# A change to a kernel

A Trainium2 kernel in raw Bass. Each change is traced through the code before it is run; then its result is given, and at the end why.

## The inputs

From the reference program:

~~~python
D_MODEL = 1024
BATCH = 1
SEQ = 1024
DEPTH = 2
DEC_BATCH = 8
DEC_SEQ = 8
PAST_LEN = 8192
PAGE_SIZE = 128
N_AB_LAYERS = (DEPTH + 1) // 2
N_CD_LAYERS = DEPTH // 2
D_A = D_MODEL // 2
CONV_A = 3
N_HEADS_B = 8
NOPE_DIM = 64
ROPE_DIM = 32
V_DIM = 64
Q_RANK = 384
KV_RANK = 256
ROPE_THETA = 10000.0
Q_BLOCK = 128
D_C = D_MODEL // 2
CONV_C = 31
D_D = D_MODEL // 2
G_D = 8
CHUNK = 128
D_FF = ((8 * D_MODEL // 3 + 255) // 256) * 256
D_IN_AB = 3 * D_A + Q_RANK + KV_RANK + ROPE_DIM
D_MIX_AB = D_A + N_HEADS_B * V_DIM
D_IN_CD = 2 * D_C + 2 * D_D
D_MIX_CD = D_C + D_D
EPS = 1e-6
NEG_INF = -1e30
SCALE_B = (NOPE_DIM + ROPE_DIM) ** -0.5
kernel_name = 'hybrid_shortconv_mla_conformer_gmlp_step'
~~~

The reference program's inputs, by name, type and shape:

~~~text
x_prompt: float32 [1, 1024, 1024]
x_sample: float32 [8, 8, 1024]
cache_ckv: float32 [1, 640, 128, 256]
cache_kpe: float32 [1, 640, 128, 32]
state_conv_a: float32 [1, 8, 2, 512]
state_conv_c: float32 [1, 8, 30, 512]
page_table: int32 [8, 64]
c_prompt: float32 [1, 1024]
c_sample: float32 [8, 1024]
w_mod: float32 [2, 1024, 6144]
b_mod: float32 [2, 6144]
norm_mix_pre: float32 [2, 1024]
norm_mix_post: float32 [2, 1024]
norm_ffn_pre: float32 [2, 1024]
norm_ffn_post: float32 [2, 1024]
w_in_ab: float32 [1, 1024, 2208]
conv_a_w: float32 [1, 3, 512]
q_norm: float32 [1, 384]
w_q_up: float32 [1, 384, 768]
kv_norm: float32 [1, 256]
w_kv_up: float32 [1, 256, 1024]
w_out_ab: float32 [1, 1024, 1024]
w_in_cd: float32 [1, 1024, 2048]
conv_c_w: float32 [1, 31, 512]
conv_c_b: float32 [1, 512]
ln_c_g: float32 [1, 512]
ln_c_b: float32 [1, 512]
ln_v_g: float32 [1, 512]
ln_v_b: float32 [1, 512]
w_spatial: float32 [1, 8, 128, 128]
b_spatial: float32 [1, 8, 128]
w_out_cd: float32 [1, 1024, 1024]
w_ffn_gate: float32 [2, 1024, 2816]
w_ffn_up: float32 [2, 1024, 2816]
w_ffn_down: float32 [2, 2816, 1024]
~~~

## The kernel

This version passes the check below. Parts that the changes do not touch are left out, as marked.

~~~python
from contextlib import ExitStack
import numpy as np
import concourse.bass as bass
from concourse import mybir
ALU = mybir.AluOpType
ACT = mybir.ActivationFunctionType
AX = mybir.AxisListType
F32 = mybir.dt.float32
F32R = mybir.dt.float32r
I32 = mybir.dt.int32
ds = bass.ds
P = 128
D = 1024
KD = D // P
NPR = 1024
NB, NT = 8, 8
NSA = NB * NT
T = NPR + NSA
Q = T // 4
DA = 512
KA = DA // P
NH, NOPE, ROPE, VD = 8, 64, 32, 64
QR, KR = 384, 256
QH = NOPE + ROPE
PAGE, NPG, PAST = 128, 64, 8192
CONVA, CONVC = 3, 31
# ... lines 27 to 31 left out
DIN_AB = 3 * DA + QR + KR + ROPE
DIN_CD = 4 * DA
EPS = 1e-6
SCALE = float(QH) ** -0.5
# ... lines 36 to 47 left out
M_SHM, M_SCM, M_GM, M_SHF, M_SCF, M_GF = 0, 8, 16, 24, 32, 40
NM = 48
# ... lines 50 to 125 left out
def sum_quarters(pe, c, bank, sq, start, stop):
    for q in range(4):
        ins = pe.matmul(c.ps[32 * q:32 * q + 32, bank, 0:Q], c.ones[:, 0:32], sq[:, q * Q:(q + 1) * Q],
# ... lines 129 to 135 left out
class Stream:
# ... lines 137 to 167 left out
    def products(self, pe, u, turn, n, HS, m=P):
# ... lines 169 to 171 left out
def three_pass(pe, ps, bank, w, HS, K, col, m, k0=0, k1=None):
# ... lines 173 to 213 left out
def stage_tail(c, HS, l, w_out, spill, nxt, out, ring, split, w_ahead):
# ... lines 215 to 221 left out
    with Stage(nc) as cm:
# ... lines 223 to 247 left out
        sig_done, gated, hid_hi, hid_lo, y_set, f_squared, f_taken, turned, o_copied = sems(
            nc, cm, "sig_done", "gated", "hid_hi", "hid_lo", "y_set", "f_squared", "f_taken", "turned", "o_copied")
# ... lines 250 to 267 left out
        def qs(q):
            return slice(q * Q, (q + 1) * Q)
# ... lines 270 to 384 left out
        def _(pe):
# ... lines 386 to 394 left out
            def product(n, b, t, slot, q):
                free(n)
                pe.wait_ge(w_lo, t + 1)
                wt = slots[slot].rearrange("p a (k n) -> p a k n", k=KD)
                for k in range(KD):
                    for j, (a, e) in enumerate(((0, 0), (0, 1), (1, 0))):
                        ins = pe.matmul(bank(b), wt[:, a, k, :], HS[:, e, k, qs(q)], start=(k == 0 and j == 0),
                                        stop=(k == KD - 1 and j == 2))
                ins.then_inc(computed, 1)
# ... lines 404 to 410 left out
            def sum_y(q):
# ... lines 412 to 414 left out
                pe.matmul(c.ps[:, 6, 0:Q], c.ones[:, :], y_sum(q), start=True, stop=True).then_inc(y_summed, 1)
            def sum_x(p, q):
# ... lines 417 to 420 left out
                pe.matmul(c.ps[:, 7, 0:Q], c.ones[:, :], x_sum[:, 0:Q], start=True, stop=True).then_inc(x_summed, 1)
            def add_f(q, d):
# ... lines 423 to 425 left out
                pe.matmul(c.ps[:, 6, 0:Q], c.ones[:, :], sqa[d % 2][:, :], start=(d == 0), stop=(d == KD - 1)
                          ).then_inc(f_taken, 1)
            for q in range(4):
                for d in range(KD):
# ... lines 430 to 435 left out
                    product(U.mix(d, q), U.mix(d, q), d, d, q)
            for q in range(4):
                for t in range(4):
# ... lines 439 to 444 left out
                    product(U.first(t, q), U.first(t, q), KD + t, early_slot(KD + t), q)
            with pe.Fori(1, NGRP - 1) as i:
                for q in range(4):
                    product(U.gate(i, 0, q), U.gate(0, 0, q), group_tile(i, 0), 0, q)
# ... lines 449 to 453 left out
                for q in range(4):
                    product(U.up(i, 0, q), U.up(0, 0, q), group_tile(i, 3), 3, q)
                for q in range(4):
                    product(U.gate(i, 1, q), U.gate(0, 1, q), group_tile(i, 4), 4, q)
                for q in range(4):
                    product(U.up(i, 1, q), U.up(0, 1, q), group_tile(i, 5), 5, q)
            def final(q):
                for t, pos in enumerate((0, 3, 4, 5)):
                    product(U.final(t, q), U.final(t, q), group_tile(NGRP - 1, pos), pos, q)
# ... lines 463 to 513 left out
        def _(act):
            def to_hi(t, slot, u, turn, done):
                if done is not None:
                    act.wait_ge(computed, done)
                act.wait_ge(w_in[u], 16 * turn + 16)
                act.activation(slots[slot][:, 0, :], raw[u][:, :], ACT.Copy).then_inc(w_hi, 1)
            def early_hi(t):
                to_hi(t, early_slot(t), early_raw[t], early_turn[t], U.mix(early_slot(t), 3) + 1 if t >= KD else None)
            def empty(d, q):
# ... lines 523 to 533 left out
                act.activation(dst, bank(n), ACT.Square, scale=D ** -0.5).then_inc(y_squared, 1)
                g = c.mod[:, NM * l + M_GM + d, 0:1]
                if q < 3:
                    act.activation(Y[:, d, qs(q)], bank(n), ACT.Copy, scale=g).then_inc(freed_act, 1)
                else:
                    act.activation(Y[:, d, 3 * Q:NPR], bank(n)[:, 0:QP], ACT.Copy, scale=g)
                    act.activation(Y[:, d, NPR:T], bank(n)[:, QP:Q], ACT.Copy).then_inc(freed_act, 1)
            def square_x(p, q, i):
# ... lines 542 to 558 left out
                act.activation(two(dst), Y[:, 2 * i:2 * i + 2, qs(q)], ACT.Square, scale=D ** -0.5).then_inc(x_squared, 1)
            def root_y(p, q):
# ... lines 561 to 567 left out
                act.activation(rs[0][:, :], c.ps[:, 6, 0:Q], ACT.Sqrt, bias=c.eps[:, 0:1]).then_inc(y_root, 1)
            def root_x(p, q):
# ... lines 570 to 575 left out
                act.activation(rs[1][:, :], c.ps[:, 7, 0:Q], ACT.Sqrt, bias=c.eps[:, 0:1]).then_inc(x_root, 1)
            def high(q, k):
                n = Q if q < 3 else QP
                act.wait_ge(h_made, 8 * q + k + 1)
                act.activation(HS[:, 0, k, q * Q:q * Q + n], h_first[k % 2][:, 0:n], ACT.Identity,
                               bias=c.mod[:, NM * l + M_SHF + k, 0:1]).then_inc(h_hi, 1)
            def scaled_high(q, k):
# ... lines 583 to 586 left out
                t, bias, scale = h_next[k % 4][:, 0:n], c.mod[:, m + shift + k, 0:1], c.mod[:, m + part + k, 0:1]
                act.activation(HS[:, 0, k, q * Q:q * Q + n], t, ACT.Identity, bias=bias, scale=scale)
                act.activation(t, t, ACT.Identity, bias=bias, scale=scale).then_inc(h_hi, 1)
# ... lines 590 to 644 left out
            def to_hi_group(i, pos, done):
                to_hi(None, pos, pos % 2, i * 3 + (1 + pos // 2), done)
# ... lines 647 to 693 left out
            def square_f(q, d):
                n = 8 * q + d
                act.wait_ge(y_set, n + 1)
                if n >= 2:
                    act.wait_ge(f_taken, n - 1)
                act.activation(sqa[d % 2][:, :], Y[:, d, qs(q)], ACT.Square, scale=D ** -0.5).then_inc(f_squared, 1)
# ... lines 700 to 716 left out
            for f in range(2):
                to_hi(None, 1 + f, f, T_LAST // 2 - 2, U.SEAM)
# ... lines 719 to 732 left out
            def next_high(k):
                layer, part, shift = nxt
                act.wait_ge(h_made, 32 + 24 + k + 1)
                act.activation(HS[:, 0, k, 3 * Q:NPR], h_next[k % 4][:, 0:QP], ACT.Identity,
                               bias=c.mod[:, NM * layer + shift + k, 0:1]).then_inc(h_hi, 1)
# ... lines 738 to 763 left out
        def _(pool):
            def to_lo(t, slot, u):
                pool.wait_ge(w_hi, t + 1)
                pool.tensor_tensor(slots[slot][:, 1, :], raw[u][:, :], slots[slot][:, 0, :].bitcast(F32), ALU.subtract
                                   ).then_inc(w_lo, 1)
            def early_lo(t):
                to_lo(t, early_slot(t), early_raw[t])
# ... lines 771 to 818 left out
            with pool.Fori(1, NGRP) as i:
                for pos in range(6):
                    to_lo(group_tile(i, pos), pos, pos % 2)
            for f in range(2):
                to_lo(T_LAST + f, 1 + f, f)
# ... lines 824 to 839 left out
        def _(dve):
# ... lines 841 to 845 left out
            def gate_samples(p, part):
# ... lines 847 to 849 left out
                else:
                    dve.wait_ge(y_set, 32)
# ... lines 852 to 1020 left out
            def finish(d, q):
                n = U.close(d, q)
                dve.wait_ge(computed, n + 1)
                dve.tensor_tensor(Y[:, d, qs(q)], Y[:, d, qs(q)], bank(n), ALU.add).then_inc(y_set, 1)
                dve.wait_ge(y_set, 8 * q + d + 1)
# ... lines 1026 to 1128 left out
def stage_begin(c, X, spill, x_spilled):
    nc = c.nc
    with Stage(nc) as cm:
# ... lines 1132 to 1134 left out
        san = tile(nc, cm, "state_a_nat", [16, DA])
        scn = tile(nc, cm, "state_c_nat", [120, 2, DA])
# ... lines 1137 to 1199 left out
        def _(pool):
            pool.memset(c.ones[:, :], 1.0).then_inc(ones_set, 1)
            pool.memset(c.eps[:, :], EPS).then_inc(ones_set, 1)
# ... lines 1203 to 1208 left out
        def _(act):
# ... lines 1210 to 1215 left out
            for t in range(XT + 1):
# ... lines 1217 to 1221 left out
                act.activation(square[0:n, :], src, ACT.Square, scale=D ** -0.5, accum_out=r[0:n, t:t + 1]
# ... lines 1223 to 1225 left out
            act.activation(r[:, 0:XT], r[:, 0:XT], ACT.Sqrt, bias=c.eps[:, 0:1]).then_inc(rooted, 1)
            act.activation(r[0:NSA, XT:XT + 1], r[0:NSA, XT:XT + 1], ACT.Sqrt, bias=c.eps[0:NSA, 0:1]).then_inc(rooted, 1)
# ... lines 1228 to 1243 left out
        def _(pe):
# ... lines 1245 to 1286 left out
            for t in range(XT + 1):
                n = held(t)
                ins = pe.matmul(c.ps[:, t // 4, (t % 4) * P:(t % 4) * P + n], c.ones[0:n, :], c.x_scale[0:n, t * P:t * P + n],
# ... lines 1290 to 1350 left out
def front_column(t):
# ... lines 1352 to 1354 left out
    return {"cq": 3 * DA, "ckv": 3 * DA + QR, "go": 0, "gi": DA, "xa": 2 * DA}[kind] + s * P
def stage_front(c, HS, ya, cq, ckv, kq, tab, ctok, spill, x_spilled):
# ... lines 1357 to 1363 left out
    NTL = NPR // P + 1
# ... lines 1365 to 1372 left out
    token_at = {34 + 2 * t: t for t in range(NTL)}
# ... lines 1374 to 1377 left out
    with Stage(nc) as cm:
# ... lines 1379 to 1383 left out
        last = tile(nc, cm, "z_last", [P, KA, 18])
        last_t = tile(nc, cm, "z_last_t", [18, DA])
# ... lines 1386 to 1405 left out
        def qs(q):
            return slice(q * Q, (q + 1) * Q)
# ... lines 1408 to 1417 left out
        def _(sp):
# ... lines 1419 to 1430 left out
            def store_tokens(t):
                sp.wait_ge(tok_copied, 2 * t + 2)
                if t < NTL - 1:
# ... lines 1434 to 1461 left out
        def _(pe):
            def product(n):
                t, q = units[n]
                if n >= NBK:
                    wait_free(pe, n - NBK)
                if t >= 2:
                    pe.wait_ge(w_lo, t - 1)
                if n < 16:
                    pe.wait_ge(h_lo, 8 * (q + 1) + (1 if q == 3 else 0))
                wt = w[t % NSL][:, :, :].rearrange("p a (k n) -> p a k n", k=KD)
                for k in range(KD):
                    for j, (a, e) in enumerate(((0, 0), (0, 1), (1, 0))):
                        ins = pe.matmul(bank(n), wt[:, a, k, :], HS[:, e, k, qs(q)], start=(k == 0 and j == 0),
                                        stop=(k == KD - 1 and j == 2))
                ins.then_inc(computed, 1)
            def sum_squares(j):
# ... lines 1478 to 1484 left out
                pe.matmul(c.ps[:, 5, 0:Q], c.ones[:, :], ss[j // 4][:, qs(q)], start=True, stop=True).then_inc(summed, 1)
# ... lines 1486 to 1492 left out
            def turn_tokens(t):
                n = P if t < NTL - 1 else NSA
# ... lines 1495 to 1516 left out
            for n in range(N + 2):
# ... lines 1518 to 1527 left out
                if n < N:
                    product(n)
            pe.wait_ge(last_set, KA)
            pe.wait_ge(tok_copied, 2 * NTL)
            for k in range(KA):
                ins = pe.transpose(c.ps[0:18, 5, k * P:(k + 1) * P], last[:, k, :], c.ident)
            ins.then_inc(last_turned, 1)
        @block.scalar
        def _(act):
            def first_high(k):
                act.wait_ge(h_made, k + 1)
                act.activation(HS[:, 0, k, 0:Q], hr[k % 4], ACT.Identity, bias=c.mod[:, M_SHM + k, 0:1]).then_inc(h_hi, 1)
            def high(q, k):
                n = Q if q < 3 else QP
                act.wait_ge(h_made, 8 * q + k + 1)
                t, bias, scale = hr[k % 4][:, 0:n], c.mod[:, M_SHM + k, 0:1], c.mod[:, M_SCM + k, 0:1]
                act.activation(HS[:, 0, k, q * Q:q * Q + n], t, ACT.Identity, bias=bias, scale=scale)
                act.activation(t, t, ACT.Identity, bias=bias, scale=scale).then_inc(h_hi, 1)
            def to_hi(t):
                if t >= 4:
                    act.wait_ge(computed, hi_after[t] + 1)
                act.wait_ge(w_in[t % 2], 16 * (t // 2 - 1) + 16)
                act.activation(w[t % NSL][:, 0, :], raw[t % 2][:, :], ACT.Copy).then_inc(w_hi, 1)
            def empty(n):
# ... lines 1552 to 1554 left out
                if kind in ("cq", "ckv"):
# ... lines 1556 to 1565 left out
                    act.activation(dst, bank(n), ACT.Square, scale=width ** -0.5).then_inc(squared, 1)
# ... lines 1567 to 1578 left out
            def root(j):
                act.wait_ge(summed, j + 1)
                act.activation(ss[j // 4][:, qs(j % 4)], c.ps[:, 5, 0:Q], ACT.Sqrt, bias=c.eps[:, 0:1]).then_inc(rooted, 1)
# ... lines 1582 to 1586 left out
            def copy_tokens(t):
                n = P if t < NTL - 1 else NSA
# ... lines 1589 to 1591 left out
                dst = ct[t % 2][:, :] if t < NTL - 1 else ctok[:, :]
# ... lines 1593 to 1596 left out
            to_hi(2)
            to_hi(3)
            act.wait_ge(x_spilled, 16)
            for n in range(N + 2):
                if n in sum_at:
                    root(sum_at[n])
# ... lines 1603 to 1606 left out
                if n < N:
# ... lines 1608 to 1616 left out
                    for t in range(4, NFT):
                        if hi_after[t] == n:
                            to_hi(t)
        @block.gpsimd
        def _(pool):
# ... lines 1622 to 1626 left out
            def to_lo(t):
                pool.wait_ge(w_hi, t - 1)
                pool.tensor_tensor(w[t % NSL][:, 1, :], raw[t % 2][:, :], w[t % NSL][:, 0, :].bitcast(F32), ALU.subtract
                                   ).then_inc(w_lo, 1)
            def add(n):
                t, q = units[n]
                m = square_slot(n)
                pool.wait_ge(squared, sum(FRONT[u][0] in ("cq", "ckv") for u, _ in units[:n + 1]))
                if m >= 1:
                    pool.wait_ge(added, m)
                acc = ss[t == 4][:, qs(q)]
                pool.tensor_tensor(acc, acc, sq[m % 2], ALU.add).then_inc(added, 1)
            to_lo(2)
            to_lo(3)
            for n in range(N):
# ... lines 1642 to 1647 left out
                for t in range(4, NFT):
                    if hi_after[t] == n:
                        to_lo(t)
        @block.vector
        def _(dve):
# ... lines 1653 to 1698 left out
            def conv(j):
# ... lines 1700 to 1708 left out
                dve.tensor_copy(last[:, j, 0:2], z[:, NPR - 2:NPR])
                step(dve.tensor_copy(last[:, j, 2:18].rearrange("p (b k) -> p b k", k=2), zs[:, :, 8:10]))
# ... lines 1711 to 1774 left out
            dve.tensor_copy(last_t[:, :], c.ps[0:18, 5, 0:DA]).then_inc(last_out, 1)
def stage_attention(c, cq, ckv, kq, tab, yb, qlat, qpe):
    nc = c.nc
    NQ = NPR // P
    NU = NH * NQ
    NP2 = NU // 2
    with Stage(nc) as cm:
# ... lines 1782 to 1809 left out
        for u in range(NU):
# ... lines 1811 to 1820 left out
        def _(pe):
# ... lines 1822 to 1906 left out
            for u in range(NU + 2):
                if u + 2 < NU:
                    scores(u + 2)
                if 1 <= u <= NU:
# ... lines 1911 to 1914 left out
        def _(act):
# ... lines 1916 to 1926 left out
            def exp(u):
# ... lines 1928 to 1933 left out
                act.activation(pr[u % 3][:, 0:n], sc[u % 2][:, 0:n], ACT.Exp, bias=st[u % 4][:, 1:2], scale=SCALE,
# ... lines 1935 to 1946 left out
            for u in range(NU + 3):
                if u < NU:
                    exp(u)
                if 2 <= u < NU + 2:
# ... lines 1951 to 1954 left out
        def _(dve):
# ... lines 1956 to 1979 left out
            def maxes(u):
# ... lines 1981 to 1991 left out
                dve.tensor_scalar(s[:, 1:2], s[:, 0:1], -SCALE, None, ALU.mult).then_inc(biased, 1)
# ... lines 1993 to 2002 left out
            for u in range(NU):
                invert(u)
                if u + 2 < NU:
                    maxes(u + 2)
        @block.gpsimd
        def _(pool):
# ... lines 2009 to 2019 left out
            for u in range(NU):
# ... lines 2021 to 2024 left out
def stage_paged(c, ckv, kq, ctok, qlat, qpe, yb, ring, w_next):
# ... lines 2026 to 2031 left out
    with Stage(nc) as cm:
# ... lines 2033 to 2062 left out
        S_ = c.ps[:, 4:6, 0:W // 2]
# ... lines 2064 to 2098 left out
        def _(pe):
# ... lines 2100 to 2123 left out
            def scores(g):
# ... lines 2125 to 2129 left out
                def latent(k):
                    for r in range(2):
                        for e in range(2):
                            last = pe.matmul(S_[64 * e:64 * e + 64, r, :],
                                             qlat[:, k, 2 * i + e, :, :].rearrange("p h t -> p (h t)"),
                                             cT[u][:, e, k, r * 2 * P:(r + 1) * 2 * P], start=(k == 0), stop=(k == 1))
                    return last
# ... lines 2137 to 2206 left out
        def _(act):
# ... lines 2208 to 2221 left out
            def exps(g):
# ... lines 2223 to 2225 left out
                act.activation(mx[u][:, 2:3], prev, ACT.Exp, bias=mx[u][:, 1:2], scale=SCALE)
                if g >= 2:
                    act.wait_ge(pt_turned, g - 1)
                act.activation(pr[u][:, :].rearrange("p (r n) -> p r n", r=2), S_, ACT.Exp, bias=mx[u][:, 1:2], scale=SCALE,
                               accum_out=mx[u][:, 3:4]).then_inc(exped, 1)
            act.wait_ge(own_step, 3)
            for i in range(NPAIR):
                act.activation(own_p[:, i, :], own[:, i * NSA:(i + 1) * NSA], ACT.Exp, bias=own_b[:, i:i + 1],
                               scale=SCALE, accum_out=ls[:, i:i + 1]).then_inc(own_exped, 1)
# ... lines 2235 to 2248 left out
        def _(dve):
# ... lines 2250 to 2255 left out
            def maxes(g):
# ... lines 2257 to 2263 left out
                dve.tensor_scalar(mx[u][:, 1:2], mx[u][:, 0:1], -SCALE, None, ALU.mult).then_inc(biased, 1)
# ... lines 2265 to 2285 left out
            step(dve.tensor_scalar(own_b[:, :], own_m[:, :], -SCALE, None, ALU.mult))
# ... lines 2287 to 2318 left out
CD_ORDER = (2, 3, 0, 1)
CD_TILES = [(kind, j) for j in range(KA) for kind in ("g", "a")] + [("v", s) for s in CD_SLOT] + [("u", s) for s in CD_SLOT]
CD_COLUMN = {"a": 0, "g": DA, "u": 2 * DA, "v": 3 * DA}
NTL = NPR // P + 1
TOKENS = [NTL - 1] + list(range(NTL - 1))
CD_UNITS = ([(kind, 0, q) for q in range(4) for kind in ("g", "a")]
            + [(kind, j, q) for j in range(1, KA) for kind in ("g", "a") for q in range(4)]
            + [("v", t, 0) for t in TOKENS] + [("s", t, 0) for t in TOKENS]
            + [("u", s, q) for q in CD_ORDER for s in ((0, 3, 2, 1) if q != CD_ORDER[3] else (0, 1, 3, 2))])
CD_AT = {u: n for n, u in enumerate(CD_UNITS)}
TAPS_P = (10, 11, 12, 13)
TAPS_V = tuple(CONVC - n for n in TAPS_P)
def stage_cd(c, HS, ring, w_next):
# ... lines 2332 to 2336 left out
    NV, NU = CD_AT["v", TOKENS[0], 0], CD_AT["u", 0, CD_ORDER[0]]
    NS = CD_AT["s", TOKENS[0], 0]
# ... lines 2339 to 2342 left out
    steps = [(0, d, h) for h in range(2) for d in range(TAPS_V[0])]
    steps += [(j, d, h) for j in (1, 2) for d in range(TAPS_V[j]) for h in range(2)]
    steps += [(3, d, h) for h in (1, 0) for d in range(TAPS_V[3])]
    products = [(0, i, h) for h in (0, 1) for i in range(TAPS_P[0])]
    products += [(j, i, None) for j in (1, 2) for i in range(TAPS_P[j])]
    products += [(3, i, h) for h in (1, 0) for i in range(TAPS_P[3])]
    steps_of = [2 * sum(TAPS_V[:j]) for j in range(KA + 1)]
    steps_mid = steps_of[3] + TAPS_V[3]
    adds_before = [sum(i > 0 for _, i, _ in products[:m]) for m in range(len(products) + 1)]
    adds_mid = adds_before[len(products) - TAPS_P[3]]
    adds_all = adds_before[-1]
    raw, wall = ring
    rows = {t: P if t < NTL - 1 else NSA for t in range(NTL)}
    def last_use(t):
        kind, j = CD_TILES[t]
        return NS - 1 if kind == "v" else at[kind, j, CD_ORDER[3] if kind == "u" else 3]
    hi_after = {t: last_use(t - 4) for t in range(4, len(CD_TILES) + 1)}
    hi_after[len(CD_TILES) + 1] = last_use(len(CD_TILES) - 1)
    hi_slot = {t: hi_after[t] if t < 12 else NS for t in range(4, len(CD_TILES))}
    def slot(t):
        return CD_SLOT[t % 4] if t < len(CD_TILES) else t - len(CD_TILES)
    def last_u(i):
        return NU + KA * i + KA - 1
    def steps_by(n):
        if n < 16:
            return max(0, min(steps_of[1], 4 * (n - 3)))
        if n < NV:
            return steps_of[1] + (steps_of[3] - 17 - steps_of[1]) * (n - 15) // 16
# ... lines 2371 to 2377 stand in the diff
        last = len(products) - 2 * TAPS_P[3]
# ... lines 2379 to 2385 stand in the diff
        j, i, h = products[m]
        d = TAPS_V[j] + i
        return d, HALF if h == 1 else d, HALF if h == 0 else NPR
    def windows_by(n):
        j = min(KA - 1, n // 8 - 1)
        return CONVC * j + min(CONVC, (7 if j == KA - 1 else 6) * (n - 8 * j - 7)) if n >= 8 else 0
    with Stage(nc) as cm:
        vn = tile(nc, cm, "v_tok", [P, NTL, DA])
        wmT = tile(nc, cm, "w_sp_t", [P, GD, P])
        wms = tile(nc, cm, "w_sp_s", [NSA, GD, NSA])
        bias = tile(nc, cm, "b_sp", [P, KA, P])
        zl = tile(nc, cm, "glu_3", [P, T])
        pacc = [tile(nc, cm, f"conv_part{u}", [P, T]) for u in range(2)]
        prod = [tile(nc, cm, f"tap_product{u}", [P, T]) for u in range(2)]
        zs = tile(nc, cm, "glu_hist_s", [P, NB, H0 + NT])
        last = tile(nc, cm, "glu_last", [P, KA, H0 + NSA])
        last_t = tile(nc, cm, "glu_last_t", [H0 + NSA, DA])
        stats = tile(nc, cm, "stats", [P, NTL, 6])
        mv = tile(nc, cm, "mean_var", [P, NTL, 2])
        rstd, nmr = mv[:, :, 1], mv[:, :, 0]
        Y = c.Y
        z = [Y[:, KA + j, :] for j in range(3)] + [zl[:, :]]
        gb = Y[0:NSA, KD - 1, 0:2 * DA].rearrange("p (a d) -> p a d", a=2)
        vs = Y[0:NSA, KD - 1, 0:DA]
        wn = vn[:, 0:2, :].rearrange("p t (g s) -> p (t g) s", s=P)
        window = vn[:, 4:8, :].rearrange("p t d -> p (t d)")[:, 0:NSA * CONVC].rearrange("p (b t k) -> p b t k", b=NB, t=NT)
        ysum = pacc[0]
        w_in = sems(nc, cm, "w_in0", "w_in1")
        (w_hi, w_lo, computed, freed_act, freed_dve, conv_step, prod_made, pool_added, y_set, zs_set, last_set, windowed,
         s_reduced, sp_in, w_turned, w_masked, rep_made, rep_set, bias_set) = sems(
            nc, cm, "w_hi", "w_lo", "computed", "freed_act", "freed_dve", "conv_step", "prod_made", "pool_added", "y_set",
# ... lines 2417 to 2421 left out
        (ln_added, ln_meant, centred, squared, ln_folded, ln_var, ln_root, ln_inv, ln_scaled, sig_done, shifted, yc_set, c_hi,
         c_lo, d_hi, d_lo) = sems(
            nc, cm, "ln_added", "ln_meant", "centred", "squared", "ln_folded", "ln_var", "ln_root", "ln_inv", "ln_scaled",
            "sig_done", "shifted", "yc_set", "c_hi", "c_lo", "d_hi", "d_lo")
        block = cm.enter_context(nc.Block())
        def qs(q):
            return slice(q * Q, (q + 1) * Q)
        def four(ap):
            return ap.rearrange("p (k n) -> p k n", k=KA)
        def bank(n):
            return c.ps[:, n % NBK, :]
        def wait_free(eng, n):
            eng.wait_ge(freed_act if by_act[n] else freed_dve, freed_count[n])
        def z_ready(eng, j, q=3):
            eng.wait_ge(freed_dve, freed_count[at["a", j, q]])
# ... lines 2437 to 2449 stand in the diff
        @block.sync
        def _(sp):
            def load(t):
                if t >= 2:
                    sp.wait_ge(w_lo, t - 1)
                if t < len(CD_TILES):
                    kind, j = CD_TILES[t]
                    src = w_cols(w_d, CD_COLUMN[kind] + j * P)
                else:
                    src = w_cols(w_next, (t - len(CD_TILES)) * P)
                sp.dma_start(raw[t % 2][:, :].rearrange("p (k n) -> p k n", k=KD), src).then_inc(w_in[t % 2], 16)
# ... lines 2461 to 2463 left out
            for g in range(GD):
                e = VD * (g % 2)
                sp.dma_start(bias[e:e + VD, g // 2, :], c.b_spatial[0, g:g + 1, :].partition_broadcast(VD)
# ... lines 2467 to 2485 left out
        def _(pe):
# ... lines 2487 to 2507 left out
            def spatial(n):
# ... lines 2509 to 2511 left out
                if t == NTL - 1:
                    pe.wait_ge(rep_set, 1)
                for g in range(GD):
                    e = VD * (g % 2)
                    wt = wmT[:, g, :] if t < NTL - 1 else wms[:, g, :]
# ... lines 2517 to 2530 left out
            def row_sums():
                pe.wait_ge(rep_set, 1)
                for g in range(GD):
                    e = VD * (g % 2)
                    ins = pe.matmul(c.ps[e:e + VD, 5, (g // 2) * P:(g // 2 + 1) * P], c.ones[:, 0:VD], wmT[:, g, :],
                                    start=True, stop=True)
                ins.then_inc(rep_made, 1)
            def turn_last():
                pe.wait_ge(last_set, KA)
                pe.wait_ge(bias_set, KA)
                for k in range(KA):
                    ins = pe.transpose(c.ps[0:H0 + NSA, 5, k * P:(k + 1) * P], last[:, k, :], c.ident)
# ... lines 2543 to 2552 left out
            def first_tokens():
                wait_free(pe, NV - NBK)
                wait_free(pe, NV + 1 - NBK)
                pe.wait_ge(w_lo, 3 * KA - 1)
                token_half(NV, 1)
                token_half(NV + 1, 1)
                pe.wait_ge(w_lo, 3 * KA)
                token_half(NV, 0).then_inc(computed, 1)
                token_half(NV + 1, 0).then_inc(computed, 1)
            def mean(i):
                q = CD_ORDER[i]
                pe.wait_ge(ln_added, 2 if q >= 2 else 4)
                pe.wait_ge(y_set, 4 if q >= 2 else 5)
                if q == 3:
                    pe.wait_ge(s_reduced, KA)
                if i == 0:
# ... lines 2569 to 2583 stand in the diff
                    turn_spatial(TURN[n])
                if n == REPEAT_AT:
                    repeat_rows()
                if n == ROW_SUMS_AT:
                    row_sums()
                if n == LAST_AT:
# ... lines 2590 to 2597 stand in the diff
                elif n != NV + 1:
                    if n >= NBK:
                        wait_free(pe, n - NBK)
                    if kind == "v":
                        tokens(n)
                    elif kind == "s":
                        spatial(n)
                    else:
                        columns(n)
        @block.scalar
        def _(act):
            def to_hi(t):
                if t >= 4:
                    act.wait_ge(computed, hi_after[t] + 1)
                act.wait_ge(w_in[t % 2], 16 * (t // 2))
                act.activation(wall[:, slot(t), 0, :], raw[t % 2][:, :], ACT.Copy).then_inc(w_hi, 1)
            def product(m):
                j, i, h = products[m]
                d, lo, hi = piece(m)
                z_ready(act, j, 1 if j == 0 and h == 0 else 3)
                if i == 0:
                    if j >= 2:
                        act.wait_ge(y_set, j - 1)
                    dst = pacc[j % 2]
                else:
                    a = adds_before[m]
                    if a >= 2:
                        act.wait_ge(pool_added, a - 1)
                    dst = prod[a % 2]
                act.activation(dst[:, lo:hi], z[j][:, lo - d:hi - d], ACT.Copy, scale=tap(j, d)).then_inc(prod_made, 1)
            def history(j):
# ... lines 2629 to 2633 left out
                act.activation(last[:, j, :], z[j][:, NPR - H0:T], ACT.Copy).then_inc(last_set, 1)
            def window_tap(m):
# ... lines 2636 to 2641 left out
                act.activation(window[:, :, :, k], zs[:, :, k:k + NT], ACT.Identity, bias=b, scale=tap(j, H0 - k)
# ... lines 2643 to 2647 left out
            def root(i):
                t = TOKENS[i]
                r = rows[t]
                act.wait_ge(v_aggr, i + 1)
                act.activation(rstd[0:r, t:t + 1], rstd[0:r, t:t + 1], ACT.Sqrt, bias=c.eps[0:r, 0:1]).then_inc(v_root, 1)
            def normalise(i):
                t = TOKENS[i]
                r = rows[t]
                act.wait_ge(v_inv, 2 * i + 2)
                if t in (0, 1):
                    act.wait_ge(w_turned, 2)
                if 4 <= t < 8:
                    act.wait_ge(s_reduced, KA)
                act.activation(vn[0:r, t, :], bank(NV + i)[0:r], ACT.Identity, bias=nmr[0:r, t:t + 1],
                               scale=rstd[0:r, t:t + 1]).then_inc(v_norm, 1)
                act.wait_ge(v_norm, i + 1)
                act.sem_inc(freed_act, 1)
            def square(i):
# ... lines 2666 to 2679 stand in the diff
                act.wait_ge(ln_scaled, i + 1)
                act.wait_ge(computed, NU)
                sg = four(sigmoids[i])
                for k in range(KA):
                    g, b = c.par[:, 1, R_LG + k:R_LG + k + 1], c.par[:, 1, R_LB + k:R_LB + k + 1]
                    act.activation(sg[:, k, :], Y[:, k, qs(q)], ACT.Sigmoid, bias=b, scale=g).then_inc(sig_done, 1)
                for k in range(KA):
                    g, b = c.par[:, 1, R_LG + k:R_LG + k + 1], c.par[:, 1, R_LB + k:R_LB + k + 1]
                    if k == 0:
                        act.wait_ge(sig_done, KA * i + KA)
                    act.activation(Y[:, k, qs(q)], Y[:, k, qs(q)], ACT.Identity, bias=b, scale=g).then_inc(shifted, 1)
            def high_d(i):
                q = CD_ORDER[i]
                act.wait_ge(computed, last_u(i) + 1)
                act.wait_ge(freed_dve, freed_count[last_u(i)])
                act.activation(HS[:, 0, KA:KD, qs(q)], Y[:, KA:KD, qs(q)], ACT.Copy).then_inc(d_hi, 1)
            def high_c(i):
                q = CD_ORDER[i]
                act.wait_ge(computed, last_u(i) + 1)
                act.wait_ge(yc_set, i + 1)
                act.activation(HS[:, 0, 0:KA, qs(q)], Y[:, 0:KA, qs(q)], ACT.Copy).then_inc(c_hi, 1)
            act.sem_inc(w_hi, 2)
            for n in range(NU):
                if n == 2:
                    to_hi(2)
                    to_hi(3)
                for j in range(KA):
                    if n == 8 * j + 8:
                        history(j)
                kind = CD_UNITS[n][0]
                if kind == "g":
# ... lines 2711 to 2746 stand in the diff
            to_hi(len(CD_TILES))
            silu(3)
            high_c(2)
            to_hi(len(CD_TILES) + 1)
            high_d(3)
            high_c(3)
        @block.gpsimd
        def _(pool):
            def to_lo(t):
                pool.wait_ge(w_hi, t + 1)
                pool.tensor_tensor(wall[:, slot(t), 1, :], raw[t % 2][:, :], wall[:, slot(t), 0, :].bitcast(F32), ALU.subtract
                                   ).then_inc(w_lo, 1)
            def add(m):
                j, i, _ = products[m]
                if i == 0:
                    return
                _, lo, hi = piece(m)
                a = adds_before[m]
                pool.wait_ge(prod_made, m + 1)
                if a >= 1:
                    pool.wait_ge(pool_added, a)
                acc = pacc[j % 2][:, lo:hi]
                pool.tensor_tensor(acc, acc, prod[a % 2][:, lo:hi], ALU.add).then_inc(pool_added, 1)
            def fold(q):
                pool.wait_ge(squared, q + 1)
                s = squares[q]
# ... lines 2773 to 2775 left out
            def low_c(i):
                q = CD_ORDER[i]
# ... lines 2778 to 2780 left out
            for u in range(2):
                pool.memset(pacc[u][:, 0:TAPS_V[u]], 0.0).then_inc(cleared, 1)
            def sum_three(h):
                e = slice(HALF, T) if h else slice(0, HALF)
                pool.wait_ge(y_set, 3)
                pool.wait_ge(s_reduced, 3)
                pool.tensor_tensor(ysum[:, e], Y[:, 0, e], Y[:, 1, e], ALU.add).then_inc(ln_added, 1)
                pool.wait_ge(ln_added, 1 if h else 3)
                pool.tensor_tensor(ysum[:, e], ysum[:, e], Y[:, 2, e], ALU.add).then_inc(ln_added, 1)
            pool.sem_inc(w_lo, 2)
            to_lo(2)
            for n in range(NS):
                for m in range(products_by(n - 1), products_by(n)):
                    add(m)
                if n == 6:
                    to_lo(3)
                for t in range(4, 12):
                    if hi_slot[t] == n:
# ... lines 2799 to 2811 stand in the diff
            low_c(1)
            to_lo(len(CD_TILES))
            to_lo(len(CD_TILES) + 1)
            low_c(2)
        @block.vector
        def _(dve):
            def step(m):
                j, d, h = steps[m]
                if j == 0:
                    z_ready(dve, 0, 2 * h + 1)
                    if d >= 1:
                        dve.wait_ge(conv_step, m)
                else:
                    if d == 0:
                        z_ready(dve, j)
                        dve.wait_ge(y_set, j)
# ... lines 2828 to 2838 left out
            def finish(j):
                dve.wait_ge(conv_step, steps_of[j + 1])
                dve.wait_ge(pool_added, adds_of(j + 1))
                dve.tensor_tensor(Y[:, j, 0:NPR].rearrange("p (h n) -> p h n", h=2), c.ps[:, 6:8, :],
                                  pacc[j % 2][:, 0:NPR].rearrange("p (h n) -> p h n", h=2), ALU.add).then_inc(y_set, 1)
            def finish_half(h):
                e = slice(h * HALF, (h + 1) * HALF)
                dve.wait_ge(conv_step, steps_mid if h else steps_of[4])
                dve.wait_ge(pool_added, adds_mid if h else adds_all)
                dve.tensor_tensor(Y[:, 3, e], c.ps[:, 6 + h, :], pacc[1][:, e], ALU.add).then_inc(y_set, 1)
# ... lines 2849 to 2852 left out
            def stat(i):
                t = TOKENS[i]
                r = rows[t]
                dve.wait_ge(computed, NV + i + 1)
                dve.bn_stats(stats[0:r, t, :], bank(NV + i)[0:r]).then_inc(v_stats, 1)
# ... lines 2858 to 2867 left out
            def sample_rows():
                dve.wait_ge(v_norm, 1)
                dve.wait_ge(sp_in, 16 * (GD + 3))
                dve.tensor_tensor(vs, vn[0:NSA, NTL - 1, :], gb[:, 0, :], ALU.mult).then_inc(vs_step, 1)
# ... lines 2872 to 2885 left out
            def row_bias():
                dve.wait_ge(rep_made, 2)
                for k in range(KA):
                    dve.scalar_tensor_tensor(out=bias[:, k, :], in0=c.ps[:, 5, k * P:(k + 1) * P],
                                             scalar=c.par[:, 1, R_VB + k:R_VB + k + 1], in1=bias[:, k, :],
                                             op0=ALU.mult, op1=ALU.add).then_inc(bias_set, 1)
            def spatial(n):
                t = CD_UNITS[n][1]
                dve.wait_ge(computed, n + 1)
                if n == NS:
                    dve.wait_ge(y_set, 3)
# ... lines 2897 to 2900 left out
                for k in range(KA):
                    g = c.par[:, 1, R_VG + k:R_VG + k + 1]
                    if t < NTL - 1:
                        ins = dve.scalar_tensor_tensor(out=Y[:, KA + k, t * P:(t + 1) * P], in0=bank(n)[:, k * P:(k + 1) * P],
                                                       scalar=g, in1=bias[:, k, :], op0=ALU.mult, op1=ALU.add)
                    else:
                        src = bank(n)[:, k * NSA:(k + 1) * NSA].rearrange("p (b t) -> p b t", b=NB)
                        bb = bias[:, k, 0:NT].unsqueeze(1).broadcast_to([P, NB, NT])
# ... lines 2909 to 2915 left out
                dve.tensor_tensor(z[j][:, qs(q)], bank(n)[:, 0:Q], z[j][:, qs(q)], ALU.mult).then_inc(freed_dve, 1)
            def take_u(n):
                _, s, q = CD_UNITS[n]
                dve.wait_ge(computed, n + 1)
                dve.wait_ge(freed_dve, freed_count[NU - 1])
                dve.tensor_tensor(Y[:, KA + s, qs(q)], bank(n)[:, 0:Q], Y[:, KA + s, qs(q)], ALU.mult).then_inc(freed_dve, 1)
            def centre(i):
                q = CD_ORDER[i]
                dve.wait_ge(ln_meant, i + 1)
                m = c.ps[:, 5, 0:Q].unsqueeze(1).broadcast_to([P, KA, Q])
                dve.scalar_tensor_tensor(out=Y[:, 0:KA, qs(q)], in0=m, scalar=-1.0 / DA, in1=Y[:, 0:KA, qs(q)],
# ... lines 2927 to 2933 stand in the diff
                dve.wait_ge(squared, i + 1)
                dve.tensor_tensor(Y[:, 0:KA, qs(q)], Y[:, 0:KA, qs(q)], r.unsqueeze(1).broadcast_to([P, KA, Q]), ALU.mult
                                  ).then_inc(ln_scaled, 1)
            def gated(i):
                q = CD_ORDER[i]
                dve.wait_ge(shifted, KA * i + KA)
                dve.tensor_tensor(Y[:, 0:KA, qs(q)], Y[:, 0:KA, qs(q)], four(sigmoids[i]), ALU.mult).then_inc(yc_set, 1)
            def low_d(i):
                q = CD_ORDER[i]
                dve.wait_ge(d_hi, i + 1)
                dve.tensor_tensor(HS[:, 1, KA:KD, qs(q)], Y[:, KA:KD, qs(q)], HS[:, 0, KA:KD, qs(q)].bitcast(F32), ALU.subtract
                                  ).then_inc(d_lo, 1)
            def low_c(i):
                q = CD_ORDER[i]
# ... lines 2948 to 2950 left out
            for n in range(N):
# ... lines 2952 to 2957 left out
                for j in range(KA):
                    if n == (8 * j + 14 if j < KA - 1 else NV + 6):
                        reduce(j)
                kind = CD_UNITS[n][0]
                if NV + 2 <= n <= NS + 1:
                    invert(n - NV - 2)
                if NV + 1 <= n <= NS:
                    stat(n - NV - 1)
                if n == NV + 3:
                    sample_rows()
                for m in range(steps_by(n - 1), steps_by(n)):
                    step(m)
                    if m + 1 in steps_of[1:3]:
                        finish(steps_of.index(m + 1) - 1)
                if n < NS and steps_by(n - 1) < steps_of[3] <= steps_by(n):
                    finish(2)
                if n < NS and steps_by(n - 1) < steps_mid <= steps_by(n):
                    finish_half(1)
                if kind == "a":
                    take_a(n)
# ... lines 2978 to 2989 stand in the diff
                    gated(GATED[n])
                if kind == "u":
                    take_u(n)
                if n in LOW_D:
                    low_d(LOW_D[n])
            gated(3)
            low_d(3)
            low_c(3)
def build(nc, a, o):
    c = Core(nc, a, o)
    c.n_phys = a["cache_ckv"].shape[1]
    spill = nc.dram_tensor("x_spill", (P, KD, T), F32).ap()
    with ExitStack() as cm:
        c.ps = cm.enter_context(nc.psum_tensor("ps", [P, 8, 512], F32))
        c.cst = tile(nc, cm, "cst", [P, NC])
        c.ones = tile(nc, cm, "ones", [P, P])
        c.eps = tile(nc, cm, "eps", [P, 1])
# ... lines 3007 to 3026 left out
        with ExitStack() as sc:
# ... lines 3028 to 3030 left out
            with ExitStack() as fr:
# ... lines 3032 to 3038 left out
                HS = tile(nc, fr, "HS_in", [P, 2, KD, T], F32R, side="right")
# ... lines 3040 to 3048 left out
        HS = tile(nc, cm, "HS", [P, 2, KD, T], F32R, side="right")
# ... lines 3050 to 3080 left out
OUTS = [("y_prompt", (1, NPR, D)), ("y_sample", (NB, NT, D)), ("new_a_p", (1, 1, CONVA - 1, DA)),
        ("new_ckv_p", (1, 1, NPR, KR)), ("new_kpe_p", (1, 1, NPR, ROPE)), ("new_c_p", (1, 1, CONVC - 1, DA)),
        ("new_a_s", (1, NB, CONVA - 1, DA)), ("new_ckv_s", (1, NB, NT, KR)), ("new_kpe_s", (1, NB, NT, ROPE)),
        ("new_c_s", (1, NB, CONVC - 1, DA)), ("new_v_s", (1, NB, NT, DA))]
# ... lines 3085 to 3098 left out
~~~

## The check

Each version is built for the chip and then run in the instruction-level simulator with its race detector on. The run must end, and the outputs must be finite and agree with the reference within bounds. A version can fail by a data race, a semaphore race, a deadlock, NaN or inf, wrong values, a read of memory that it has not written, or a refusal by the build. The simulator fills memory that was never written with NaN and refuses most reads of bytes that still belong to an earlier tile.

## Change 1, to the kernel above

~~~diff
--- before.py
+++ after.py
@@ -2371,7 +2371,9 @@
         k = n - NV + 1
         if k <= 3:
             return steps_of[3] - 17 + 17 * k // 3
-        return min(steps_of[4], steps_of[3] + TAPS_V[3] * (k - 3) // 3)
+        if n < NU:
+            return min(steps_mid, steps_of[3] + TAPS_V[3] * (k - 3) // 3)
+        return min(steps_of[4], steps_mid + 3 * (n - NU + 1))
     def products_by(n):
         if n < 16:
             return max(0, min(2 * TAPS_P[0], 2 * (n - 4)))
@@ -2379,7 +2381,9 @@
         if n < NV:
             return 2 * TAPS_P[0] + (last - 7 - 2 * TAPS_P[0]) * (n - 15) // 16
         k = n - NV + 1
-        return last - 7 + 7 * k // 3 if k <= 3 else min(len(products), last + TAPS_P[3] * (k - 3) // 3)
+        if k <= 3:
+            return last - 7 + 7 * k // 3
+        return last + TAPS_P[3] * (k - 3) // 3 if k <= 6 else last + TAPS_P[3] + 4
     def adds_of(j):
         return adds_before[products.index((j, 0, None if j in (1, 2) else j // 3))]
     def piece(m):
@@ -2437,13 +2441,15 @@
         def tap(j, d):
             m = KA * (H0 - d) + j
             return c.par[:, 2, m:m + 1]
-        MEAN = {NS + 2: 0, NS + 6: 1, NU + 2: 2, NU + 4: 3}
-        VAR = {NU: 0, NU + 3: 1, NU + 6: 2, NU + 8: 3}
-        CENTRE = {NS + 2: 0, NS + 6: 1, NU + 3: 2, NU + 5: 3}
-        SCALE = {NU + 2: 0, NU + 5: 1, NU + 8: 2, NU + 10: 3}
-        GATED = {NU + 6: 0, NU + 9: 1, NU + 13: 2}
-        LOW_D = {NU + 7: 0, NU + 11: 1, NU + 15: 2}
-        squares = [prod[0][:, :], pacc[1][:, :], zl[:, :], prod[0][:, :]]
+        MEAN = {NS + 2: 0, NS + 6: 1, NU + 6: 2, NU + 7: 3}
+        VAR = {NU + 4: (0, 1), NU + 10: (2,), NU + 12: (3,)}
+        CENTRE = {NS + 2: 0, NS + 6: 1, NU + 7: 2, NU + 8: 3}
+        SCALE = {NU + 6: 0, NU + 7: 1, NU + 12: 2, NU + 13: 3}
+        GATED = {NU + 9: 0, NU + 11: 1, NU + 14: 2}
+        LOW_D = {NU + 8: 0, NU + 11: 1, NU + 15: 2}
+        VAR_BANK = (7, 5, 7, 6)
+        LATE = len(products) - TAPS_P[3] + 4
+        squares = [prod[0][:, :], prod[1][:, :], pacc[1][:, :], zl[:, :]]
         sigmoids = [vn[:, :, :].rearrange("p t d -> p (t d)")[:, q * T:(q + 1) * T] for q in range(4)]
         TURN = {16: 0, 21: 1}
         REPEAT_AT, ROW_SUMS_AT, LAST_AT, LAST_OUT_AT = 26, 30, NV + 4, NV + 6
@@ -2569,15 +2575,21 @@
                     pe.wait_ge(last_out, 1)
                 else:
                     pe.wait_ge(centred, i)
+                if i == 2:
+                    pe.wait_ge(ln_root, 2)
                 pe.matmul(c.ps[:, 5, 0:Q], c.ones[:, :], ysum[:, qs(q)], start=True, stop=False)
                 pe.matmul(c.ps[:, 5, 0:Q], c.ones[:, :], Y[:, 3, qs(q)], start=False, stop=True).then_inc(ln_meant, 1)
             def variance(i):
                 pe.wait_ge(ln_folded, 2 * i + 2)
-                if i < 2:
-                    pe.wait_ge(y_set, 4 + i)
-                else:
-                    pe.wait_ge(ln_root, i - 1)
-                pe.matmul(c.ps[:, 7 - i % 2, 0:Q], c.ones[:, :], squares[i][:, 0:Q], start=True, stop=True).then_inc(ln_var, 1)
+                if i == 0:
+                    pe.wait_ge(y_set, 4)
+                if i == 1:
+                    pe.wait_ge(centred, 2)
+                if i == 2:
+                    pe.wait_ge(ln_root, 1)
+                if i == 3:
+                    pe.wait_ge(y_set, 5)
+                pe.matmul(c.ps[:, VAR_BANK[i], 0:Q], c.ones[:, :], squares[i][:, 0:Q], start=True, stop=True).then_inc(ln_var, 1)
             pe.sem_inc(computed, CD_AHEAD)
             for n in range(CD_AHEAD, N):
                 if n in TURN:
@@ -2590,8 +2602,8 @@
                     turn_last()
                 if n in MEAN:
                     mean(MEAN[n])
-                if n in VAR:
-                    variance(VAR[n])
+                for i in VAR.get(n, ()):
+                    variance(i)
                 kind = CD_UNITS[n][0]
                 if n == NV:
                     first_tokens()
@@ -2666,14 +2678,12 @@
                 act.wait_ge(centred, i + 1)
                 if i == 0:
                     act.wait_ge(pool_added, adds_all)
-                if i == 1:
+                if i == 2:
                     act.wait_ge(y_set, 5)
-                if i == 3:
-                    act.wait_ge(ln_var, 1)
                 act.activation(four(squares[i]), Y[:, 0:KA, qs(CD_ORDER[i])], ACT.Square).then_inc(squared, 1)
             def ln_sqrt(i):
                 act.wait_ge(ln_var, i + 1)
-                act.activation(prod[1][:, qs(i)], c.ps[:, 7 - i % 2, 0:Q], ACT.Sqrt, bias=c.eps[:, 0:1], scale=1.0 / DA
+                act.activation(pacc[0][:, qs(CD_ORDER[i])], c.ps[:, VAR_BANK[i], 0:Q], ACT.Sqrt, bias=c.eps[:, 0:1], scale=1.0 / DA
                                ).then_inc(ln_root, 1)
             def silu(i):
                 q = CD_ORDER[i]
@@ -2711,36 +2721,49 @@
                     gate(n)
                 for m in range(products_by(n - 1), products_by(n)):
                     product(m)
-                    if m == products_by(n - 1) and NV < n < NS:
+                    if m == products_by(n - 1) and NV < n < NS - 2:
                         root(n - NV - 1)
+                if n == NS - 2:
+                    product(LATE)
+                    root(n - NV - 1)
+                if n == NS - 1:
+                    root(n - NV - 1)
                 if NV + 1 < n < NS:
                     normalise(n - NV - 2)
+                if n == NS - 2:
+                    product(LATE + 1)
+                if n == NS - 1:
+                    product(LATE + 2)
                 for m in range(windows_by(n - 1), windows_by(n)):
                     window_tap(m)
                 if n == NS:
+                    root(NTL - 1)
                     normalise(NTL - 2)
+                    product(LATE + 3)
+                    normalise(NTL - 1)
                     to_hi(12)
-                    root(NTL - 1)
-                    normalise(NTL - 1)
+                    product(LATE + 4)
+                    to_hi(13)
+                    for m in range(LATE + 5, len(products)):
+                        product(m)
                 for t in range(4, 12):
                     if hi_slot[t] == n:
                         to_hi(t)
-            to_hi(13)
+            to_hi(14)
+            to_hi(15)
             square(0)
             square(1)
-            to_hi(14)
-            to_hi(15)
             ln_sqrt(0)
             ln_sqrt(1)
+            high_d(0)
             silu(0)
             square(2)
-            high_d(0)
             silu(1)
             square(3)
             high_c(0)
+            high_d(1)
             ln_sqrt(2)
             ln_sqrt(3)
-            high_d(1)
             high_c(1)
             silu(2)
             high_d(2)
@@ -2799,13 +2822,18 @@
                         to_lo(t)
                 if n == NV + 5:
                     sum_three(1)
-            sum_three(0)
+            for m in range(LATE, LATE + 4):
+                add(m)
             to_lo(12)
+            add(LATE + 4)
             to_lo(13)
+            for m in range(LATE + 5, len(products)):
+                add(m)
+            to_lo(14)
+            to_lo(15)
             fold(0)
             fold(1)
-            to_lo(14)
-            to_lo(15)
+            sum_three(0)
             fold(2)
             fold(3)
             low_c(0)
@@ -2927,7 +2955,7 @@
                                          op0=ALU.mult, op1=ALU.add).then_inc(centred, 1)
             def scale(i):
                 q = CD_ORDER[i]
-                r = prod[1][:, qs(i)]
+                r = pacc[0][:, qs(q)]
                 dve.wait_ge(ln_root, i + 1)
                 dve.reciprocal(r, r).then_inc(ln_inv, 1)
                 dve.wait_ge(ln_inv, i + 1)
@@ -2978,12 +3006,14 @@
                 if n == LAST_OUT_AT:
                     dve.wait_ge(last_turned, 1)
                     dve.tensor_copy(last_t[:, :], c.ps[0:H0 + NSA, 5, 0:DA]).then_inc(last_out, 1)
-                if n in CENTRE:
+                if n in CENTRE and n < NU:
                     centre(CENTRE[n])
                 if kind == "s":
                     spatial(n)
-                if n == NU:
+                if n == NU + 5:
                     finish_half(0)
+                if n in CENTRE and n >= NU:
+                    centre(CENTRE[n])
                 if n in SCALE:
                     scale(SCALE[n])
                 if n in GATED:
~~~

### Trace

1. Hunks in order.
- `steps_by`: the last 18 convolution steps (j=3, h=0, PSUM bank 6) move to n>=NU.
- `products_by`: stops at `last + TAPS_P[3] + 4`; the rest is issued by hand.
- Tables: MEAN, VAR (now tuples), CENTRE, SCALE, GATED, LOW_D, `VAR_BANK = (7, 5, 7, 6)`, `LATE`, and `squares` over prod[0], prod[1], pacc[1], zl.
- PE: `mean(2)` gains `ln_root, 2`; `variance` gets new waits and banks; the VAR loop.
- ACT: `square` waits change; `ln_sqrt` writes pacc[0]; products, roots, normalises and tile copies are reordered, and so is the tail.
- Pool: late adds, `to_lo` 12 to 15, and `sum_three(0)` after `fold(1)`.
- DVE: `scale` uses pacc[0]; `finish_half(0)` goes to NU+5; late centres follow it.

2. Constants. T=1088, Q=272. NV=32, NS=41, NU=50, N=66. TAPS_V=(21,20,19,18), so `steps_of`=[0,42,82,120,156] and `steps_mid`=138. There are 20+11+12+26=69 products; `last`=43, `adds_mid`=51, `adds_all`=63, LATE=60.

3. Are all steps issued once, before their use? n=34 gives 120, n=37 gives 138, and n=38..49 stay at 138. n=50 gives 141, n=51 gives 144, and n=55 gives 156. The step loop precedes `finish_half(0)` in the same trip n=NU+5=55, so `conv_step, steps_of[4]` can be met. `finish(2)` still fires at n=34 and `finish_half(1)` at n=37.

4. Are all products and adds issued once, in order? `products_by` gives 38, 40, 43, 47, 51, 56, 60 for n=32..38, then stays at 60. By hand: 60 and 61 at n=39, 62 at n=40, 63, 64 and 65..68 at n=41. Pool adds 0..59 in its loop, then 60..63, 64, 65..68. Both sequences are complete.

5. Roots. The in-loop root needs a non-empty product range for n=33..38; each is non-empty, giving root(0..5). Roots 6, 7, 8 come at 39, 40, 41. `normalise(n - NV - 2)` gives 0..6 for n=34..40, then 7 and 8 at NS. Does root(8) ahead of normalise(7) make a cycle? DVE at n=41 does invert(7), which needs `v_root` from n=40, then stat(8), whose unit 40 needs bank 35, freed by normalise(3). The aggregate's lines are left out, but root(i) ahead of normalise(i-1) is already the order of the earlier trips. Invert(8) at DVE n=42 needs root(8); spatial(41) ahead of it on the DVE needs a bank freed by normalise(4). No cycle shows.

6. ACT against Pool at the hand-placed products. product(62) has a=56 and waits `pool_added` 55, meaning add(60), the first add after Pool's loop. product(64) waits add(62). product(66) has a=60 and waits 59, meaning add(64), which sits behind `to_lo(12)`; that waits `w_hi` 13, from `to_hi(12)` issued before product(64). product(67) waits add(65), behind `to_lo(13)`; `to_hi(13)` precedes product(65). The raw tile 14 load needs `w_lo` 13, given by `to_lo(12)`; tile 15 needs 14, given by `to_lo(13)`. `to_hi(14)` and `to_hi(15)` follow all products and `to_lo(14)` and `to_lo(15)` follow all adds. This closes.

7. Is there a cycle from `sum_three(0)` standing behind `fold(1)`? fold(1) needs square(1), which needs `centred` 2. centre(1) is DVE n=47 and needs mean(1): q=3, so `ln_added` 2, `y_set` 4, `centred` 1, `s_reduced` 4. None of these needs `sum_three(0)` or `finish_half(0)`. square(0) needs `adds_all`, all ahead of the folds on Pool. It closes.

8. Tail by hand.
- PE NU+0..3 need `to_lo(12..15)`, ahead of the folds.
- PE NU+4: variance(0) and (1) need fold(0), fold(1), `y_set` 4, `centred` 2; all available.
- ACT ln_sqrt(0), ln_sqrt(1), then high_d(0), needing units 50..53 taken by DVE n=50..53.
- DVE NU+5: finish_half(0) raises `y_set` to 5.
- PE NU+6: mean(2) needs `ln_added` 4, `y_set` 5, `ln_root` 2. DVE NU+6: scale(0).
- DVE NU+7: centre(2), scale(1), then take_u(57); PE NU+7 mean(3) waits `centred` 3, given before take_u(57).
- DVE NU+8: centre(3), low_d(0) with `d_hi` 1 from high_d(0).
- ACT silu(0), square(2), silu(1), square(3): `ln_scaled` 1 and 2, `centred` 3 and 4 are met.
- DVE NU+9 gated(0) releases high_c(0); high_d(1) needs take_u(57). Low_d(1) at NU+11 follows.
- PE NU+10 variance(2) and NU+12 variance(3) need fold(2), fold(3). DVE NU+12 scale(2) and NU+13 scale(3) need `ln_root` 3 and 4.
- ACT high_c(1) needs gated(1) at NU+11; silu(2) then serves gated(2) at NU+14, high_d(2) serves low_d(2) at NU+15.
Remaining gated(3), low_d(3), low_c(3) follow silu(3), high_d(3), high_c(3). No cycle.

9. PSUM banks. The Trainium skill's PSUM page says two engines on one bank and quadrant at once raise a collision, so each reuse needs a wait. Bank 7: variance(0) waits `y_set` 4 (finish_half(1) has read it); variance(2) waits `ln_root` 1. Bank 5: mean(0) waits `last_out`; mean(1) waits `centred` 1; variance(1) waits `centred` 2; mean(2) waits `ln_root` 2, the ACT read; mean(3) waits `centred` 3. Bank 6: late steps run until NU+5 and variance(3) waits `y_set` 5. The late steps in bank 6 beside ACT or PE in bank 7 are different banks. Each matmul group here opens with `start=True` in a bank no other group holds open.

10. Does `pacc[0]` as root buffer clobber `ysum`? CD_ORDER is 2,3,0,1. ln_sqrt(0) writes 544:816 and ln_sqrt(1) 816:1088, while sum_three(0) writes 0:512: disjoint. mean(3) reads 272:544, where 512:544 came from sum_three(1) and lies below 544. Each ln_sqrt(i) writes the columns mean(i) read; `ln_var` i+1 comes from a later PE matmul, and the TensorE page says matmuls complete in program order. `finish(2)` read pacc[0] before `y_set` 3, which sum_three waits. `scale` reads the same slice after `ln_root`.

11. `squares`. prod[1] for square(1): ACT already waited `pool_added, adds_all` in square(0), so no add still reads it, and its old root use is gone. pacc[1] for square(2): `y_set` 5 covers both finish_half reads and the adds behind them. zl for square(3): the late steps read zl until n=55; `centred` 4 follows finish_half(0), which waited `conv_step` 156, and ACT's own products are covered by the same `adds_all` wait, since each add waits `prod_made`. The dropped `ln_var` wait belonged to prod[0], no longer reused. All four are [P, T], and 1088 splits into four of 272.

12. pacc[1] columns 0:18 before the late h=0 products: the first product writes 18:512, and 0:20 were cleared and left alone by j=1 (from 20). No unwritten byte is read. Y[:,3,0:512], written at NU+5, is first read by mean(2) after `y_set` 5.

13. The step body's tail and the fold body are left out; their printed waits fit. The riskiest new access is ln_sqrt(1) reading bank 5 between the means, closed by `pe.wait_ge(ln_root, 2)`; next is square(3) into zl, closed by `centred` 4 behind `conv_step` 156. No fault was found, so the forecast is that the version passes.

Verdict before the run: it passes the check (chance of passing: 88 in 100).

### Result

The version passed the check. It also gave the right result on a Trainium2 chip.

## Why change 1 passed

A near version deadlocked:

~~~text
DeadlockException: Deadlock detected!
simulate(): machine quiescent with 10 timeline(s) still parked — deadlock:
  Core 0: PL waits for ACT, ACT waits for DVE, DVE waits for PE, PE waits for PL.
  The program has branches, so an instruction said to be still to come may never run.
  Core 0: PL is stuck at I-20979 (TensorTensor, kernel.py:2796): squared_18539 (Sem136) is 1 and must be >= 2. ACT I-20661 (Activation, kernel.py:2683) would add 1, but ACT is stuck at it; 2 more instructions would add to it.
[cut]
~~~

From that version to this one:

~~~diff
--- before.py
+++ after.py
@@ -2679,5 +2679,5 @@
                 if i == 0:
                     act.wait_ge(pool_added, adds_all)
-                if i == 1:
+                if i == 2:
                     act.wait_ge(y_set, 5)
                 act.activation(four(squares[i]), Y[:, 0:KA, qs(CD_ORDER[i])], ACT.Square).then_inc(squared, 1)
~~~

The easiest place to break is the order around `finish_half(0)`, which now stands at `n == NU + 5` on the DVE and raises `y_set` to 5. PE runs `variance(1)` at NU+4 and waits `ln_folded` 4. That needs `fold(1)`, then `square(1)`. So `square(1)` must not depend on `finish_half(0)`. `if i == 2:` keeps it so: `squares[1]` is now prod[1], which `finish_half` does not read (Pool's adds do, and `square(0)` has already waited for them with `adds_all`), and `pacc[1]`, which `finish_half(0)` reads, belongs to `square(2)`.

The near version has `if i == 1:` there. The message shows Pool at `squared` 1 of 2, which is the wait of `fold(1)`, and ACT I-20661 stuck, which is `square(1)`. The message names the ring of engines but not the other waits. The one line that differs makes ACT's wait `y_set` 5. By the code, the DVE is then likely held at `take_u(54)` because PE is parked before unit 54 in `variance(1)`, and PE waits for Pool's fold.

In the kernel before the change `square(1)` also waited `y_set` 5, but `finish_half(0)` stood at NU and variance 1 at NU+3, so the wait could be met. The deciding rule, that an in-order queue must not wait on work behind its own stalled consumer, comes from the code and the message.

The trace in hindsight. Step 7 decided it: `fold(1)` needs `square(1)`, and none of its waits needs `finish_half(0)`; step 11 justifies the moved wait, since `y_set` 5 guards `pacc[1]` in `square(2)`. Step 8 walked the tail with `y_set` 5 at NU+5, after `variance(1)` at NU+4. Step 5 used NBK = 5, step 8 the weight waits of `columns`, and step 10 HALF = 512; their lines are left out. Step 13 left the step and fold bodies open. The passing runs showed no fault from these, without proving each order.

To carry over. When a late accumulation is moved past the matmuls that consume earlier quarters and scratch buffers are reassigned, move each buffer's wait with the buffer, and check that no early quarter waits on the delayed step.
